# A change to a kernel

A Trainium2 kernel in Tile. Each change is traced through the code before it is run; then its result is given, and at the end why.

## The inputs

From the reference program:

~~~python
D_MODEL = 1024
BATCH = 1
SEQ = 1024
DEPTH = 1
DEC_BATCH = 8
DEC_SEQ = 4
PAST_LEN = 8192
PAGE_SIZE = 128
N_META = 16
D_MIX = 2 * D_MODEL
D_CONV_GRP = D_MODEL
D_SSM = D_MIX - D_CONV_GRP
SSM_HEAD_DIM = 64
SSM_HEADS = D_SSM // SSM_HEAD_DIM
SSM_GROUPS = 2
SSM_STATE = 128
SSM_CONV = 4
CHUNK = 128
CONF_KERNEL = 31
FFN_KERNEL = 3
D_FF = 2816
GN = SSM_GROUPS * SSM_STATE
XBC_DIM = D_SSM + 2 * GN
OFF_Z = 2 * D_CONV_GRP
OFF_XBC = OFF_Z + D_SSM
OFF_DT = OFF_XBC + XBC_DIM
IN_PROJ_DIM = OFF_DT + SSM_HEADS
EPS = 1e-5
kernel_name = "hymba_conformer_ssd_convffn_step"
_first_inputs = setup_inputs
_narrow_inputs = setup_inputs
~~~

The reference program's inputs, by name, type and shape:

~~~text
x_prompt: float32 [1, 1024, 1024]
x_sample: float32 [8, 4, 1024]
state_conf_conv: float32 [1, 8, 30, 1024]
state_xbc_conv: float32 [1, 8, 3, 1536]
state_ssm: float32 [1, 8, 16, 64, 128]
state_ffn_conv: float32 [1, 8, 2, 5632]
meta_tokens: float32 [16, 1024]
norm_mix_g: float32 [1, 1024]
w_in: float32 [1, 1024, 4624]
conf_conv_w: float32 [1, 31, 1024]
conf_conv_b: float32 [1, 1024]
conf_ln_g: float32 [1, 1024]
conf_ln_b: float32 [1, 1024]
ssm_conv_w: float32 [1, 4, 1536]
ssm_conv_b: float32 [1, 1536]
dt_bias: float32 [1, 16]
a_log: float32 [1, 16]
d_skip: float32 [1, 16]
ssm_norm_g: float32 [1, 1024]
w_out: float32 [1, 2048, 1024]
norm_ffn_g: float32 [1, 1024]
w_up: float32 [1, 1024, 5632]
ffn_conv_w: float32 [1, 3, 5632]
ffn_conv_b: float32 [1, 5632]
w_down: float32 [1, 2816, 1024]
norm_final_g: float32 [1024]
~~~

## The kernel

This version passes the check below. Parts that the changes do not touch are left out, as marked.

~~~python
from contextlib import ExitStack, contextmanager
import concourse.bass as bass
import concourse.tile as tile
from concourse import mybir
from concourse._compat import with_exitstack
F = mybir.dt.float32
R = mybir.dt.float32r
AF = mybir.ActivationFunctionType
ALU = mybir.AluOpType
AX = mybir.AxisListType
PSUM = bass.MemoryType.PSUM
P = 128
D = 1024
T = 1072
NP = 1040
NS = 32
NB = 8
KD = 8
FF = 2816
KF = 22
CH = [(0, 358), (358, 358), (716, 356)]
TT = [(128 * j, 128) for j in range(8)] + [(1024, 48)]
EPS = 1e-5
# ... lines 24 to 30 stand in the diff
CG = [(0, 352), (352, 352), (704, 352)]
CHB = 3
XB = 6
HRB = 3
FZB = 1
CRB = 1
HNA0 = True
HNA1 = True
XDA0 = True
XDA1 = True
# ... lines 41 to 46 left out
XO = 2
CONV = 1_000_000
# ... lines 49 to 52 left out
ORDER = ("p0 p1 z1 z0 x10 p2 x8 x0 x2 p3 p4 x6 z2 p5 x3 dt x7 x1 z3 s0 s0 s0 p6 s0 s0 s0 p7 x5 x4 x11 x9 s0 q0 "
         "s0 r0 z4 z7 z6 z5 l l l l l s1 s1 s1 c0 s1 q1 s1 s0 c2 s1 c3 s1 s1 c4 s1 s0 c5 s1 c6 y0 y1 r1 c7")
@with_exitstack
def hybrid_kernel(ctx: ExitStack, tc: tile.TileContext, a: dict, outs: list):
    nc = tc.nc
    (o_yp, o_ys, o_pconf, o_pxbc, o_pssm, o_pffn, o_sconf, o_sxbc, o_sssm, o_sffn) = outs
    w_in, w_out, w_up, w_down = a["w_in"][0], a["w_out"][0], a["w_up"][0], a["w_down"][0]
    @contextmanager
    def prio(p):
        old = tc.cur_priority
        tc.cur_priority = p
        yield
        tc.cur_priority = old
    const = ctx.enter_context(tc.tile_pool(name="const", bufs=1))
    wp = ctx.enter_context(tc.tile_pool(name="wp", bufs=2))
    qa = ctx.enter_context(tc.tile_pool(name="qa", bufs=4))
    qb = ctx.enter_context(tc.tile_pool(name="qb", bufs=2))
    dram = ctx.enter_context(tc.tile_pool(name="dram", bufs=1, space=bass.MemoryType.DRAM))
    ps_mm = ctx.enter_context(tc.tile_pool(name="ps_mm", bufs=PMM, space=PSUM))
    ps_bk = ctx.enter_context(tc.tile_pool(name="ps_bk", bufs=PBK, space=PSUM))
    ps_sm = ctx.enter_context(tc.tile_pool(name="ps_sm", bufs=PSM, space=PSUM))
    h_d = dram.tile([D, T], F, name="h_d")
    ob_d = dram.tile([D, T], F, name="ob_d")
    h2_d = dram.tile([D, T], F, name="h2_d")
    g0_d = dram.tile([FF, 528], F, name="g0_d")
    g1_d = dram.tile([FF, 528], F, name="g1_d")
    x_d = dram.tile([1536, T], F, name="x_d")
    y_d = dram.tile([D, T], F, name="y_d")
    z_d = dram.tile([D, T], F, name="z_d")
    acs_d = dram.tile([160, P], F, name="acs_d")
    e_d = dram.tile([160, P], F, name="e_d")
    def fmv(d):
        return d.rearrange("(k p) t -> p k t", p=P)
    def quad(nm, dt, pool=None):
        return (pool or qa).tile([P, 4, T], dt, tag="Q", name=nm)
    def chunk_tile(nm):
        return chp.tile([P, 358], F, tag="ch", name=nm)
    def bank(nm):
        return ps_bk.tile([P, 512], F, tag="bk", name=nm)
    def mm_bank(nm):
        return ps_mm.tile([P, 512], F, tag="mm", name=nm)
    def small(nm):
        return ps_sm.tile([P, 512], F, tag="sm", name=nm)
    def eo(t):
        return t.rearrange("p (m two) -> p two m", two=2)
# ... lines 98 to 117 left out
    nc.gpsimd.memset(bones[:NS, :NS], 1.0)
    b4 = bones[:NS, :NS].rearrange("p (b t) -> p b t", t=4)
# ... lines 120 to 125 left out
    bsel = const.tile([3 * NS, NB], F, name="bsel")
    for r in range(3):
        nc.gpsimd.tensor_copy(bsel[NS * r:NS * r + NS], bones[:NS, 0:NS:4])
    mhalf = const.tile([P, 1], F, name="mhalf")
    nc.gpsimd.memset(mhalf, -0.5)
    def rsqrt(dst, src, n, w=1):
        nc.vector.tensor_scalar(dst, src, EPS, None, op0=ALU.add)
        nc.gpsimd.tensor_tensor(dst, dst, mhalf[:n].to_broadcast([n, w]), op=ALU.pow)
    i16 = const.tile([32, NH], F, name="i16")
    nc.gpsimd.tensor_tensor(i16, ident[:32, 0:16], ident[:32, 16:32], op=ALU.add)
# ... lines 136 to 139 left out
    dsrc = a["d_skip"][0].rearrange("(j two) -> two j", two=2)
# ... lines 141 to 147 left out
    def chain(ins):
        ins = ins.ins
        if ins.engine in last:
            tc.add_manual_dep(ins, last[ins.engine].name,
                              mybir.DependencyInfo(mybir.DependencyClass.NoSync, mybir.DependencyReason.DATA),
                              reason="order of the start")
        last[ins.engine] = ins
# ... lines 155 to 165 left out
    def load_w(src, kk):
# ... lines 167 to 169 left out
        with prio(URGENT):
# ... lines 171 to 173 left out
    def products(w, kk, mh, ml, ci, chained=False, order=None, tick=None, ch=CH):
        hi, lo = w
        c0, n = ch[ci]
        ps = mm_bank("mm")
        for j, k in enumerate(order or range(kk)):
# ... lines 179 to 196 left out
    sc, sx, sd = ExitStack(), ExitStack(), ExitStack()
    chp = sc.enter_context(tc.tile_pool(name="chp", bufs=CHB))
    pc = sc.enter_context(tc.tile_pool(name="pc", bufs=1))
    uh, ul = qk(u_hi), qk(u_lo)
    def gate(sgs):
        def ev(ci, c0, n, ps):
            sg = chunk_tile("sg")
            with prio(URGENT):
# ... lines 205 to 207 left out
    def glu(i, sgs, gs):
        gb = planes(i)
        def ev(ci, c0, n, ps):
            sg = sgs[ci]
            with prio(URGENT):
                n0 = min(n, NP - c0)
                nc.vector.scalar_tensor_tensor(gb[:, :, 15 + c0 // 2:15 + (c0 + n0) // 2], eo(sg[:, :n0]), 1.0,
                                               eo(ps[:, :n0]), op0=ALU.add, op1=ALU.mult)
                if n0 < n:
                    nc.vector.scalar_tensor_tensor(
                        gs[:, :, 30:34], sg[:, n0:n].rearrange("p (b t) -> p b t", t=4), 1.0,
                        ps[:, n0:n].rearrange("p (b t) -> p b t", t=4), op0=ALU.add, op1=ALU.mult)
        return ev
    def planes(i):
        return gq[i // 4][:, i % 4, :].rearrange("p (two m) -> p two m", two=2)
    with ExitStack() as s0:
        with tc.using_default_side("right"):
            p0 = s0.enter_context(tc.tile_pool(name="p0", bufs=1))
# ... lines 226 to 240 left out
        uf = flat[0][:, T:T + KD * 384].rearrange("p (k t) -> p k t", k=KD)
# ... lines 242 to 248 left out
        rt = [p0.tile([P, 3], F, name=f"rt{g}") for g in range(3)]
        prs = {}
        def square(j):
            n, g = TT[j][1], j // 3
            if j % 3 == 0:
                nc.gpsimd.memset(rt[g], 1.0)
            chain(nc.scalar.activation(junk[:n], xts[j][:n], AF.Square, scale=1.0 / 32,
                                       accum_out=rt[g][:n, j % 3:j % 3 + 1]))
        def turn(j):
            (c0, n), g = TT[j], j // 3
            o = c0 - GR[g][0]
            for q in range(2):
                px = bank("px")
# ... lines 262 to 265 left out
        def rstd(g):
            chain(nc.vector.tensor_scalar(rt[g], rt[g], EPS, None, op0=ALU.add))
            nc.gpsimd.tensor_tensor(rt[g], rt[g], mhalf.to_broadcast([P, 3]), op=ALU.pow)
        def spread(g):
            chain(nc.vector.tensor_tensor(dg, ident.unsqueeze(1).to_broadcast([P, 3, P]),
                                          rt[g].unsqueeze(2).to_broadcast([P, 3, P]), op=ALU.mult))
            prs[g] = small("pr")
            chain(nc.tensor.matmul(prs[g][:, 0:3 * P], ones, dg.rearrange("p a b -> p (a b)"), start=True, stop=True))
        def two(g, i):
# ... lines 275 to 282 left out
        def high(g, i):
            u, hi, lo = two(g, i)
            chain(nc.scalar.copy(hi, u))
        def low(g, i):
            u, hi, lo = two(g, i)
# ... lines 288 to 296 left out
        def load_vectors():
            nc.sync.dma_start(rv[0:31, :], a["conf_conv_w"][0])
            for i, nm in enumerate(("conf_conv_b", "conf_ln_g", "conf_ln_b", "ssm_norm_g", "norm_ffn_g")):
                nc.sync.dma_start(rv[31 + i:32 + i, :], a[nm])
            for h, rx in enumerate(rxs):
# ... lines 302 to 305 left out
        def conv_vectors():
# ... lines 307 to 312 left out
            chain(nc.vector.tensor_tensor(fsum[:, :, 0:15], confv[:, :, 0:30:2], confv[:, :, 1:31:2], op=ALU.add))
# ... lines 314 to 329 left out
        def pair0(ci, i):
            c0, n = CH[ci]
            if i == 0:
                pss[:] = [mm_bank("mm") for _ in range(2)]
# ... lines 334 to 342 left out
        def group(g, between):
# ... lines 344 to 357 left out
            nc.gpsimd.dma_start(fmv(h_d)[:, :, c0:c0 + n], xT[g][:, :, :n])
# ... lines 359 to 375 left out
    with tc.using_default_side("right"):
        px_ = sx.enter_context(tc.tile_pool(name="pxb", bufs=2))
    def in_tile(col, evac):
        gemm(load_w(w_in[:, col:col + P], KD), KD, uh, ul, evac)
    class Rows:
# ... lines 381 to 387 left out
            return self.ex[:, k - self.w:k]
        def flush(self, force=False):
            n = len(self.todo) * self.w
            if not (len(self.todo) == self.cap or force and n):
                return
            with prio(URGENT):
                pe = small("pe")
                nc.tensor.transpose(pe[:n, 0:P], self.ex[:, 0:n], ident)
                er = self.fixed[1] if self.fixed else self.pool.tile([P, P], F, tag="er", name="er", bufs=1)
# ... lines 397 to 407 stand in the diff
            in_tile(D + i * P, gate(sgs))
        gb = planes(i)
        gs = pc.tile([P, NB, 34], F, tag="gs", name="gs", bufs=2) if i else gs0
        st = pc.tile([120, 2, P], F, tag="st", name="st", bufs=2)
        src = a["state_conf_conv"][0].rearrange("b r c -> (b r) c")[:, i * P:(i + 1) * P]
        nc.sync.dma_start(st, src.rearrange("(h r) c -> r h c", h=2))
        pst = small("pst")
        for h in range(2):
            nc.tensor.transpose(pst[:, 120 * h:120 * h + 120], st[:, h, :], ident[:120, :120])
# ... lines 417 to 423 stand in the diff
        with prio(URGENT):
            nc.scalar.activation(eo(ex[:, 0:30]), gb[:, :, 520:535], AF.Copy, scale=0.5)
            nc.scalar.activation(ex[:, 30:62].rearrange("p (b t) -> p b t", t=4), gs[:, :, 30:34], AF.Copy, scale=0.5)
        conf_rows.flush()
        with prio(URGENT + 1):
            cs = pc.tile([P, NS], F, tag="cs", name="cs", bufs=2)
            for h in range(2):
                pr = pc.tile([P, NS // 2, CW], F, tag="pr", name="pr", bufs=1)
                win = bass.AP(tensor=gs.tensor, offset=gs.offset + 136 * h, ap=[gs.ap[0], [34, 4], [1, 4], [1, CW]])
# ... lines 433 to 435 left out
                nc.vector.tensor_reduce(cs[:, 16 * h:16 * h + 16], pr, axis=AX.X, op=ALU.add)
        HP = NP // 2
        with prio(CVP if CVP is not None else tc.cur_priority):
            E, O = gb[:, 0, :], gb[:, 1, :]
            z = pc.tile([P, 536], F, tag="fz", name="fz", bufs=FZB)
            nc.vector.tensor_tensor(z[:, 0:535], O[:, 0:535], E[:, 1:536], op=ALU.add)
# ... lines 442 to 448 left out
            for j in range(1, 16):
                nc.vector.scalar_tensor_tensor(pe_[:, 0:HP + (j < 15)], E[:, j:j + HP + (j < 15)], wv(2 * j),
                                               pe_[:, 0:HP + (j < 15)], op0=ALU.mult, op1=ALU.add)
            for j in range(1, 15):
                nc.vector.scalar_tensor_tensor(po_, O[:, j:j + HP], wv(2 * j + 1), po_, op0=ALU.mult, op1=ALU.add)
            nc.scalar.activation(pz, z[:, 0:HP], AF.Identity, scale=sv(0), bias=sv(16))
            for j in range(1, 16):
                nc.vector.scalar_tensor_tensor(pz, z[:, j:j + HP], sv(j), pz, op0=ALU.mult, op1=ALU.add)
            cg = gq[i // 4][:, i % 4, :]
            ca = cg[:, 0:NP].rearrange("p (m two) -> p m two", two=2)
            nc.vector.tensor_tensor(ca[:, :, 0], pe_[:, 0:HP], po_, op=ALU.add)
            nc.vector.tensor_tensor(pz, pz, pe_[:, 1:HP + 1], op=ALU.subtract)
            nc.vector.tensor_tensor(ca[:, :, 1], pz, po_, op=ALU.subtract)
            nc.vector.tensor_scalar(cg[:, NP:T], cs, confv[:, i, 31:32], None, op0=ALU.add)
    def emit_xbc(j):
        fb = px_.tile([P, 1099], F, tag="fb", name="fb")
        fs = fb[:, 1043:1099].rearrange("p (b t) -> p b t", t=7)
        nc.gpsimd.memset(fb[:, 0:3], 0.0)
        nc.scalar.copy(fs[:, :, 0:3], xbcv[:, j, 0:24].rearrange("p (b r) -> p b r", r=3))
        def ev(ci, c0, n, ps):
            with prio(URGENT):
                n0 = min(n, NP - c0)
                nc.scalar.copy(fb[:, 3 + c0:3 + c0 + n0], ps[:, :n0])
# ... lines 472 to 476 left out
        with prio(URGENT):
            nc.scalar.copy(ex[:, 0:3], fb[:, 3 + 1037:3 + 1040])
            nc.scalar.copy(ex[:, 3:27].rearrange("p (b t) -> p b t", t=3), fs[:, :, 4:7])
        xbc_rows.flush()
        dst = px_.tile([P, 1096], F, tag="xo", name="xo", bufs=XO)
        ds = fb[:, 0:NS].rearrange("p (b t) -> p b t", t=4)
        with prio(XP):
            for k in range(4):
                w = xbcv[:, j, 24 + k:25 + k]
                if k == 0:
                    nc.scalar.activation(dst, fb[:, k:k + 1096], AF.Identity, scale=w, bias=xbcv[:, j, 28:29])
                else:
                    nc.vector.scalar_tensor_tensor(dst, fb[:, k:k + 1096], w, dst, op0=ALU.mult, op1=ALU.add)
# ... lines 490 to 497 stand in the diff
            with prio(URGENT):
# ... lines 499 to 505 stand in the diff
        wd = sp[0].tile([P, KD, 2 * NH], R, name="wdh")
        nc.scalar.copy(wd[:, :, 0:NH], raw)
        nc.vector.tensor_tensor(wd[:, :, NH:], raw, wd[:, :, 0:NH].bitcast(F), op=ALU.subtract)
        dp = sp[0].tile([32, T], F, name="dp")
        for c0, n in CH:
            ps = ps_mm.tile([P, 512], F, tag="mm", name="mm")
            for k in range(KD):
                nc.tensor.matmul(ps[:32, :n], wd[:, k, :], uh(k)[:, c0:c0 + n], start=(k == 0), stop=False)
                nc.tensor.matmul(ps[:32, :n], wd[:, k, :], ul(k)[:, c0:c0 + n], start=False, stop=(k == KD - 1))
# ... lines 515 to 517 left out
        grp = [(128 * c, 128) for c in range(8)] + [(1024, 16), (NP, NS)]
        for c, (c0, n) in enumerate(grp):
            nc.tensor.matmul(pdv[:n, c, :], dp[:, c0:c0 + n], i16, start=True, stop=True)
        q = lambda nm: sp[0].tile([P, 10, NH], F, name=nm)
        x, e, s, s2, pl = q("sx"), cdt, q("s1"), dss, acs
        nc.vector.memset(x, 0.0)
        for sl, n in ((slice(0, 8), 128), (slice(8, 9), 16), (slice(9, 10), NS)):
            w_ = sl.stop - sl.start
            nc.vector.tensor_tensor(x[:n, sl, :], pdv[:n, sl, :],
                                    dtb[:n].unsqueeze(1).to_broadcast([n, w_, NH]), op=ALU.add)
        nc.vector.scalar_tensor_tensor(e, x, -1.0, x, op0=ALU.mult, op1=ALU.min)
        nc.scalar.activation(e, e, AF.Exp)
        nc.vector.tensor_scalar(s, e, 2.0, None, op0=ALU.add)
# ... lines 531 to 535 left out
        for d in (13, 11, 9, 7, 5, 3):
            nc.vector.scalar_tensor_tensor(pl, pl, 1.0 / d, s2, op0=ALU.add, op1=ALU.mult)
        nc.vector.scalar_tensor_tensor(pl, pl, 1.0, s, op0=ALU.add, op1=ALU.mult)
        nc.vector.memset(dts, 0.0)
        for sl, n in ((slice(0, 8), 128), (slice(8, 9), 16), (slice(9, 10), NS)):
            nc.vector.scalar_tensor_tensor(dts[:n, sl, :], x[:n, sl, :], 0.0, pl[:n, sl, :],
                                           op0=ALU.max, op1=ALU.add)
# ... lines 543 to 560 left out
        for nm, dd, fn in (("ar", acs_d, AF.Copy), ("ae", e_d, AF.Exp)):
            dst = sp[0].tile([P, 2, P], F, name=nm)
            nc.scalar.activation(dst[:, 0, :], pc_[:, 0:P], fn)
            nc.scalar.activation(dst[:32, 1, :], pc_[:32, P:2 * P], fn)
            nc.sync.dma_start(dd[0:P, :], dst[:, 0, :])
            nc.sync.dma_start(dd[P:160, :], dst[:32, 1, :])
    hT = [None, None]
    sp = [None]
    left = {}
    def ssd(g, c, t0, L, mask, first=False, sample=False):
        p2 = sp[0]
        hna, xda, xdt_, xde_, rld = ((HNA0, XDA0, XDT0, XDE0, RLD0), (HNA1, XDA1, XDT1, XDE1, RLD1))[g]
        cols = slice(t0, t0 + L)
        hg = 8 * g
        xc = p2.tile([P, 6, P], F, tag="xc", name="xc", bufs=2)
        nc.sync.dma_start(xc[:, 0:4, :L], fmv(x_d)[:, 4 * g:4 * g + 4, cols])
        nc.sync.dma_start(xc[:, 4:6, :L], fmv(x_d)[:, 8 + g:11 + g:2, cols])
        Bf, Cf = xc[:, 4, :L], xc[:, 5, :L]
        pt = bank("ptx")
        for k in range(4):
            nc.tensor.transpose(pt[:L, k * P:(k + 1) * P], xc[:, k, :L], ident)
        xdt = p2.tile([P, 512], F, tag="xdt", name="xdt", bufs=2)
        if sample:
            kept = px_.tile([P, 1099], F, tag="fb", name="kept")
            xde, bt = kept[:NS, 0:512], kept[:NS, 512:640]
# ... lines 586 to 588 left out
        for dst, sc_, dve in ((xdt, dts, xdt_), (xde, dss, xde_)):
            if dve:
                nc.vector.tensor_tensor(h8(dst[:L]), h8(pt[:L]),
                                        sc_[:L, c, hg:hg + 8].unsqueeze(2).to_broadcast([L, 8, 64]), op=ALU.mult)
                continue
            for h in range(8):
                hs = slice(64 * h, 64 * h + 64)
                nc.scalar.activation(dst[:L, hs], pt[:L, hs], AF.Copy, scale=sc_[:L, c, hg + h:hg + h + 1])
# ... lines 597 to 603 left out
        if not first:
            for s in range(2):
                nc.sync.dma_start(
                    et[64 * s:64 * s + 64, :, :L],
                    e_d[16 * c + hg:16 * c + hg + 8, 0:L].rearrange("(j two) l -> two j l", two=2)[s]
# ... lines 609 to 611 left out
        elif not first:
            po = v4(bank("po"))
            for q in range(4):
                nc.tensor.matmul(po[:, q, :L], hT[g][:, q * P:(q + 1) * P], Cf, start=True, stop=True)
        pd = v4(bank("pd"))
        for q2 in range(2):
            h0 = hg + 4 * q2
            ab = p2.tile([P, 4, P], F, tag="ab", name="ab", bufs=3)
            nc.sync.dma_start(ab[:L, :, :L], acs_d[16 * c + h0:16 * c + h0 + 4, 0:L].partition_broadcast(L))
            for h in range(4):
                av, sv = ab[:L, h, :L], acs[:L, c, h0 + h:h0 + h + 1]
# ... lines 623 to 626 left out
            nc.scalar.activation(ab[:L, :, :L], ab[:L, :, :L], AF.Exp, scale=1.0 if rld else -1.0)
            nc.vector.tensor_tensor(ab[:L, :, :L], ab[:L, :, :L],
                                    cbm[:L, :L].unsqueeze(1).to_broadcast([L, 4, L]), op=ALU.mult)
            for q in (2 * q2, 2 * q2 + 1):
                for s in range(2):
                    hh = 2 * q + s
                    nc.tensor.matmul(pd[64 * s:64 * s + 64, q, :L], xdt[:L, 64 * hh:64 * hh + 64],
                                     ab[:L, hh - 4 * q2, :L], start=True, stop=True)
        src = pd
        if not first:
            if sample:
                keep = kept[:, 640:640 + 4 * NB].rearrange("p (q b) -> p q b", b=NB)
                nc.vector.tensor_copy(keep, et[:, :, 3:NS:4])
                left[g] = (keep, xde, bt)
            nc.vector.tensor_tensor(et[:, :, :L], po[:, :, :L], et[:, :, :L], op=ALU.mult)
            nc.vector.tensor_tensor(et[:, :, :L], pd[:, :, :L], et[:, :, :L], op=ALU.add)
            src = et
        if xda:
            for q in range(4):
                nc.scalar.activation(xc[:, q, :L], xc[:, q, :L], AF.Copy, scale=dbc[:, 4 * g + q:4 * g + q + 1])
            nc.vector.tensor_tensor(et[:, :, :L], src[:, :, :L], xc[:, 0:4, :L], op=ALU.add)
        for q in range(0 if xda else 4):
            nc.vector.scalar_tensor_tensor(et[:, q, :L], xc[:, q, :L], dbc[:, 4 * g + q:4 * g + q + 1],
                                           src[:, q, :L], op0=ALU.mult, op1=ALU.add)
        if not sample:
            pst = bank("pst")
# ... lines 653 to 656 left out
            else:
                if hna:
                    for h in range(8):
                        hs = slice(64 * h, 64 * h + 64)
                        nc.scalar.activation(hn[:, hs], hT[g][:, hs], AF.Copy, scale=cdt[:, c, hg + h:hg + h + 1])
# ... lines 662 to 664 left out
                nc.vector.tensor_tensor(hn, pst, hn, op=ALU.add)
            hT[g] = hn
        zt = p2.tile([P, 4, P], F, tag="zt", name="zt", bufs=2)
        nc.sync.dma_start(zt[:, :, :L], fmv(z_d)[:, 4 * g:4 * g + 4, cols])
        y = et[:, :, :L]
        nc.vector.tensor_tensor(y, y, zt[:, :, :L], op=ALU.mult)
        nc.scalar.activation(zt[:, :, :L], y, AF.Square)
        pn = small("pn")
        zs = p2.tile([P, P], F, tag="cbm", name="zs", bufs=2)
        nc.vector.tensor_reduce(zs[:, :L], zt[:, :, :L].rearrange("p q l -> p l q"), axis=AX.X, op=ALU.add)
        nc.tensor.matmul(pn[:L, 0:1], zs[:, :L], ones_g, start=True, stop=True)
        rt = p2.tile([P, 1], F, tag="rt", name="rt")
        rsqrt(rt[:L], pn[:L, 0:1], L)
        rs = p2.tile([P, P], F, tag="rs", name="rs", bufs=2)
# ... lines 679 to 691 stand in the diff
        po = v4(bank("pos"))
        for b in range(NB):
            h0 = sample_h0(g, b, (sp[0], "ab"))
            hts = sp[0].tile([P, 4, P], F, tag="xdt", name="h0T", bufs=2)
            ph = bank("ph")
            for q in range(4):
                nc.tensor.transpose(ph[:, q * P:(q + 1) * P], h0[:, q, :], ident)
            nc.scalar.copy(hts.rearrange("p q n -> p (q n)"), ph)
            for q in range(4):
                nc.tensor.matmul(po[:, q, 4 * b:4 * b + 4], hts[:, q, :], Cf[:, 4 * b:4 * b + 4],
                                 start=True, stop=True)
        return po
    def sample_states(g):
        dec, xde, bt = left[g]
        def stack(t, f, rows):
            h1, h2, lo = [t[NS * r:NS * r + NS] for r in rows]
            nc.scalar.copy(h1, f)
            nc.scalar.copy(h2, f)
            nc.vector.tensor_tensor(lo, f, h1.bitcast(F), op=ALU.subtract)
        rr = px_.tile([P, 1099], R, tag="fb", name="rr")
        x3, t3, b3 = rr[:, 0:512], rr[:, 512:640], rr[:, 640:896].rearrange("p (b n) -> p b n", n=P)
        stack(x3, xde[:NS], (0, 2, 1))
        stack(t3, bt[:NS], (0, 1, 2))
        for b0 in range(0, NB, 2):
            nc.vector.tensor_tensor(b3[:3 * NS], t3[:3 * NS].bitcast(F).unsqueeze(1).to_broadcast([3 * NS, 2, P]),
                                    bsel[:, b0:b0 + 2].unsqueeze(2).to_broadcast([3 * NS, 2, P]), op=ALU.mult)
            phs = [bank("phs") for _ in range(2)]
            for q in range(4):
# ... lines 720 to 738 stand in the diff
        yield lambda: ssd(g, 8, 1024, 16, tri)
        yield lambda: ssd_state_out(g)
# ... lines 741 to 751 stand in the diff
                pts.append(pt)
            mv = p2.tile([P, 4], F, tag="mv", name="mv", bufs=2)
            nc.vector.bn_aggr(mv[:n, 0:2], bs[:n])
            rsqrt(mv[:n, 2:3], mv[:n, 1:2], n)
            nc.vector.scalar_tensor_tensor(mv[:n, 3:4], mv[:n, 0:1], -1.0, mv[:n, 2:3],
                                           op0=ALU.mult, op1=ALU.mult)
            cn = p2.tile([P, D], F, tag="cn", name="cn", bufs=2)
            for h in range(2):
                cv = cn[:n, 512 * h:512 * h + 512]
                if h < CND:
                    nc.vector.tensor_scalar(cv, pts[h][:n], mv[:n, 2:3], mv[:n, 3:4], op0=ALU.mult, op1=ALU.add)
                else:
                    nc.scalar.activation(cv, pts[h][:n], AF.Identity, scale=mv[:n, 2:3], bias=mv[:n, 3:4])
            cns.append(cn)
        for q in range(4):
            pb = bank("pb").rearrange("p (k c) -> p k c", k=2)
            for k in range(2):
                kk = 2 * q + k
                for (o, n), cn in zip(parts, cns):
                    nc.tensor.transpose(pb[:, k, o:o + n], cn[:n, kk * P:(kk + 1) * P], ident[:n, :n])
                nc.scalar.activation(cf[kk // 4][:, kk % 4, b0:b0 + w], pb[:, k, 0:w], AF.Silu,
                                     scale=confv[:, kk, 32:33], bias=confv[:, kk, 33:34])
            if q % 2:
                c = cf[q // 2][:, :, b0:b0 + w]
                hi = c_hi[q // 2][:, :, b0:b0 + w]
                (nc.vector.tensor_copy if HID else nc.scalar.copy)(hi, c)
                nc.vector.tensor_tensor(c_lo[q // 2][:, :, b0:b0 + w], c, hi.bitcast(F), op=ALU.subtract)
    c_hi, c_lo, y_hi, y_lo = [], [], [], []
    def row_tile(nm):
        return px_.tile([P, 1096], F, tag="xo", name=nm, bufs=XO)[:, 0:T]
    def split_y(p, g, tiles):
        c0, n = HALF[p]
        for k in range(4 * g, 4 * g + 4):
            t = tiles()
            nc.sync.dma_start(t[:, :2 * n], y_d[k * P:(k + 1) * P, c0:c0 + 2 * n])
            sg = confv[:, k, 34:35]
            nc.scalar.activation(y_hi[p][:, k, :], t[:, :2 * n], AF.Copy, scale=sg)
            nc.vector.scalar_tensor_tensor(y_lo[p][:, k, :], t[:, :2 * n], sg, y_hi[p][:, k, :].bitcast(F),
                                           op0=ALU.mult, op1=ALU.subtract)
    def y_quads(p, pool):
# ... lines 792 to 797 stand in the diff
        nc.sync.dma_start(hr[:, F0:T], h_d[rows, F0:T])
        def ev(ci, c0, n, ps):
# ... lines 800 to 806 stand in the diff
        rf = tiles()[:20, :]
        cc = slice(t0 * P, (t0 + nt) * P)
        nc.sync.dma_start(rf[0:16, :nt * P], a["state_ffn_conv"][0].rearrange("b r c -> (b r) c")[:, cc])
        nc.sync.dma_start(rf[16:19, :nt * P], a["ffn_conv_w"][0][:, cc])
        nc.sync.dma_start(rf[19:20, :nt * P], a["ffn_conv_b"][:, cc])
        def turn():
            pv = small("pv")
            for k in range(nt):
# ... lines 815 to 822 stand in the diff
    for it, item in enumerate(items):
        kind = item[0]
        if kind == "p":
            emit_pair(int(item[1:]))
        elif kind == "x":
            emit_xbc(int(item[1:]))
        elif kind == "z":
            emit_z(int(item[1:]))
        elif kind == "d":
            with tc.using_default_side("right"), tc.tile_pool(name="pdt", bufs=1) as sp[0], prio(URGENT + 3):
                emit_dt()
            with tc.using_default_side("right"):
                sp[0] = sd.enter_context(tc.tile_pool(name="ssd", bufs=1))
# ... lines 836 to 838 left out
        elif kind == "q":
            ssd(int(item[1:]), 9, NP, NS, btri, sample=True)
        elif kind == "r":
            sample_states(int(item[1:]))
        elif kind == "l":
            if not c_hi:
                sc.close()
                lnp = lns.enter_context(tc.tile_pool(name="pln", bufs=1))
                c_hi.extend(quad(f"c_hi{i}", R) for i in range(2))
                c_lo.extend(quad(f"c_lo{i}", R) for i in range(2))
            with prio(LNP if LNP is not None else tc.cur_priority):
                ln_part(lnp, gq, *lblocks.pop(0))
            if not lblocks:
                lns.close()
                pfv = ctx.enter_context(tc.tile_pool(name="pfv", bufs=1))
                ffnv = pfv.tile([P, 44, 20], F, name="ffnv")
        elif item == "c0":
            first2 = [out_c(m) for m in range(2)]
            for ci in range(3):
                for w, ev in first2:
                    gemm(w, KD, qk(c_hi), qk(c_lo), ev, (ci,), CHO)
        elif kind == "c":
            w, ev = out_c(int(item[1:]))
            gemm(w, KD, qk(c_hi), qk(c_lo), ev, ch=CHO)
        elif kind == "y":
            g = int(item[1:])
# ... lines 865 to 891 stand in the diff
    H[1] = quad("H1", F, qb).rearrange("p k t -> p (k t)")[:, :8 * 528].rearrange("p (k t) -> p k t", k=8)
    tq.append(quad("tq4", R, qb))
    slots = [(q, i) for q in tq for i in range(4)]
    moving = [{}, {}]
    def put(p, nm, pair):
        n = HALF[p][1]
        for hl, (q, i) in enumerate(pair):
            off = 4 * 266 * i
            moving[p][nm, hl] = q.rearrange("p k t -> p (k t)")[:, off:off + 4 * n].rearrange("p (k t) -> p k t", k=4)
    for j, nm in enumerate(("B11", "B21", "B22", "T2", "T1", "T3", "T4")):
        put(0, nm, slots[2 * j:2 * j + 2])
# ... lines 903 to 914 left out
    tick.after = False
    class Rstd:
        def __init__(self, p, ab):
            self.n = HALF[p][1]
            self.ab = ab
            self.rt = rts[ab]
            self.cut = [(o, min(P, self.n - o)) for o in range(0, self.n, P)]
        def sums(self):
            o0, rt = self.ab * self.n, self.rt
            with prio(URGENT):
                pn = small("pn")
                nc.vector.memset(rt, 1.0)
                for i, (o, w) in enumerate(self.cut):
                    chain(nc.tensor.matmul(pn[:w, i:i + 1], sq[:, o0 + o:o0 + o + w], ones_d, start=True, stop=True))
                for i, (o, w) in enumerate(self.cut):
                    nc.vector.tensor_scalar(rt[:w, i:i + 1], pn[:w, i:i + 1], EPS, None, op0=ALU.add)
                nc.gpsimd.tensor_tensor(rt, rt, mhalf.to_broadcast([P, 3]), op=ALU.pow)
        def spread(self):
            o0, rt = self.ab * self.n, self.rt
            with prio(URGENT):
                pr = small("pr")
                for i, (o, w) in enumerate(self.cut):
                    dg = dgs[i % 2]
                    nc.vector.tensor_scalar(dg[:w, :w], ident[:w, :w], rt[:w, i:i + 1], None, op0=ALU.mult)
                    chain(nc.tensor.matmul(pr[:, o:o + w], ones[:w, :], dg[:w, :w], start=True, stop=True))
                nc.scalar.copy(rsb[:, o0:o0 + self.n], pr[:, :self.n])
    def split(p, nm, src):
        hi, lo = moving[p][nm, 0], moving[p][nm, 1]
        nc.scalar.copy(hi, src)
        nc.vector.tensor_tensor(lo, src, hi.bitcast(F), op=ALU.subtract)
    def blocks(p):
        n, h = HALF[p][1], H[p]
        return h[:, 0:4, 0:n], h[:, 0:4, n:2 * n], h[:, 4:8, 0:n], h[:, 4:8, n:2 * n]
    def prepare(p):
        n, h = HALF[p][1], H[p]
# ... lines 950 to 954 left out
        for nm, b in (("B21", 2), ("B12", 1), ("B22", 3)):
            split(p, nm, blocks(p)[b])
# ... lines 957 to 963 left out
        split(p, "T1", b11)
        sub(b21, b21, b22)
        split(p, "T3", b12)
        split(p, "T4", b21)
    turns = []
    def out_y(p):
        c0, n = HALF[p]
        ch = [(0, n), (n, n)]
        yk = lambda l: (lambda k: l[p][:, k, :])
# ... lines 973 to 981 stand in the diff
                cs = slice(ci * n, ci * n + n)
# ... lines 983 to 989 stand in the diff
                if last_m:
# ... lines 991 to 997 stand in the diff
                    if m:
                        nc.vector.tensor_tensor(sq[:, cs], sq[:, cs], t[:, cs], op=ALU.add)
            if p == 0:
                if m in (0, 2):
                    split_y(1, m // 2, lambda: tmp_tile("yt"))
                elif m > 2:
                    turns.append(ffn_rows_in(8 * (m - 3), lambda: tmp_tile("rf")))
            if m > 3 and p == 0 or turns and p == 1:
                turns.pop(0)()
            if p == 1 and m == 0:
                turns.append(ffn_rows_in(40, lambda: tmp_tile("rf")))
# ... lines 1009 to 1015 left out
    for nm, j in (("B11", 14), ("T4", 16), ("T3", 18), ("B21", 20), ("B22", 22), ("T2", 24), ("T1", 26)):
        put(1, nm, slots[j:j + 2])
    put(1, "B12", slots[18:20])
    ys.close()
    pf = fs_.enter_context(tc.tile_pool(name="pf", bufs=1, reuse_waits="tile"))
# ... lines 1021 to 1026 left out
    sums = shared[:, 0:KD * P].rearrange("p (k c) -> p k c", c=P)
    halves = [0]
    def unit(src, kk=KD, pool=None):
# ... lines 1030 to 1035 left out
        with prio(URGENT):
# ... lines 1037 to 1041 left out
    def pair_weights(i):
        r1, r2 = [load_raw(w_up[:, c:c + P], KD, None if i % 2 == 0 else spare[:, KD * P * j:KD * P * (j + 1)])
                  for j, c in enumerate((i * P, (KF + i) * P))]
        a11, a12, a21, a22 = r1[:, 0:4, :], r1[:, 4:8, :], r2[:, 0:4, :], r2[:, 4:8, :]
        s1, s2 = sums[:, 0:4, :], sums[:, 4:8, :]
        u1 = unit(r1)
        with prio(URGENT):
            nc.vector.tensor_tensor(s1, a21, a22, op=ALU.add)
            nc.vector.tensor_tensor(s2, s1, a11, op=ALU.subtract)
        u2 = unit(sums)
        with prio(URGENT):
            nc.vector.tensor_tensor(a21, a11, a21, op=ALU.subtract)
        u3 = unit(r2)
        with prio(URGENT):
# ... lines 1056 to 1058 left out
    def block(w, p, ps, st, mv, start):
        hi, lo = w[st]
        bh, bl = moving[p][mv, 0], moving[p][mv, 1]
        n = HALF[p][1]
# ... lines 1063 to 1067 left out
    def places(p, t):
        fb = fbs[p][t]
        if p == 0:
            return [[(fb[:, 0:266], slice(0, 266))], [(fb[:, 266:532], slice(0, 266))]]
        smp = fb[:, 498:546].rearrange("p (b t) -> p b t", t=6)[:, :, 2:6]
        return [[(fb[:, 2:266], slice(0, 264))], [(fb[:, 266:498], slice(0, 232)), (smp, slice(232, 264))]]
    def like(dst, src):
        return src.rearrange("p (b t) -> p b t", t=4) if len(dst.shape) == 3 else src
    def snapshot(ps, pl):
        with prio(URGENT):
            for dst, c in pl:
                nc.scalar.copy(dst, like(dst, ps[:, c]))
    def classic(i, p, ws):
        for t, (a1, a2) in enumerate(ws):
            for j in range(2):
                ps = (bank if t else mm_bank)("C")
# ... lines 1084 to 1087 left out
    def stage(i, p, w):
        X, Y, Z = {}, {}, {}
        g, v = places(p, 0), places(p, 1)
        def add(ps, pl):
            with prio(URGENT):
                for dst, c in pl:
                    nc.vector.tensor_tensor(dst, like(dst, ps[:, c]), dst, op=ALU.add)
        def first():
            X[0] = bank("X")
            block(w, p, X[0], "A11", "B11", True)
        def middle():
            snapshot(X[0], g[0])
            Y[0] = mm_bank("Y")
            block(w, p, Y[0], "A12", "B21", True)
            add(Y[0], g[0])
            block(w, p, X[0], "S2", "T2", False)
            snapshot(X[0], g[1])
            Z[0] = mm_bank("Z")
# ... lines 1106 to 1108 left out
            add(Z[0], v[1])
        def end():
# ... lines 1111 to 1113 left out
            add(Z[0], g[1])
            finish_stage(i, p)
        return first, middle, end
    def finish_stage(i, p):
        nj = 530 if p == 0 else 544
        if p == 0:
            for t in range(2):
                dst = fbs[1][t][:, 0:2] if i else carry[:, t, :]
                nc.scalar.copy(dst, fbs[0][t][:, 530:532])
# ... lines 1123 to 1136 left out
        j0 = 2 if p == 0 else 0
        cg, cv = cgs[p][:, 0:nj], cvs[p][:, 0:nj]
        for t, co in ((0, cg), (1, cv)):
            fb, m = fbs[p][t], i + t * KF
            nc.scalar.activation(co[:, j0:nj], fb[:, j0:nj], AF.Identity, scale=ffnv[:, m, 16:17],
                                 bias=ffnv[:, m, 19:20])
            for k in range(1, 3):
                nc.vector.scalar_tensor_tensor(co[:, j0:nj], fb[:, k + j0:k + nj], ffnv[:, m, 16 + k:17 + k],
                                               co[:, j0:nj], op0=ALU.mult, op1=ALU.add)
        nc.scalar.activation(cg[:, j0:nj], cg[:, j0:nj], AF.Silu)
# ... lines 1147 to 1161 stand in the diff
    classic(1, 0, ws[1])
    classic(1, 1, ws[1])
    classic(0, 1, ws[0])
    combine(1)
    spare = quad("spare", F, qb).rearrange("p k t -> p (k t)")
    KP = [(0, 8), (8, 8), (16, 6)]
    def g_tiles(c):
        n = CG[c][1]
        pools = [qa] * 4 if c % 2 == 0 else [qb, qb, qa2, qa2]
        qs = [quad(f"g{c}_{i}", R, pl).rearrange("p k t -> p (k t)") for i, pl in enumerate(pools)]
        return [lambda k, w=1, h=h: qs[2 * (k // 12) + h][:, (k % 12) * n:(k % 12 + w) * n] for h in range(2)]
    def load_g(c, g, k, raw):
        c0, n = CG[c]
        rv = raw.rearrange("p (k t) -> p k t", k=2)
        for d, o in ((g0_d, 0), (g1_d, 528)):
# ... lines 1177 to 1183 left out
    for i in range(2, KF):
        w = pair_weights(i)
        for p in range(2):
# ... lines 1187 to 1190 left out
            if (i, p) == (KF - 1, 1):
                g = g_tiles(0)
                for j, k in enumerate(range(0, KF, 2)):
# ... lines 1194 to 1198 left out
    fs_.close()
    pb_ = ctx.enter_context(tc.tile_pool(name="pb", bufs=1, reuse_waits="tile"))
    gf = pb_.tile([P, D], F, name="gf")
    nc.sync.dma_start(gf, a["norm_final_g"].partition_broadcast(P))
    def down(c, g, after):
        c0, n = CG[c]
# ... lines 1205 to 1207 left out
        for m in range(KD):
            h = pb_.tile([P, 352], F, tag="hc", name="hc", bufs=12)
            nc.sync.dma_start(h, h2_d[m * P:(m + 1) * P, 16 + c0:16 + c0 + n])
            ps = (mm_bank if m % 2 else bank)("mmd")
# ... lines 1212 to 1218 left out
            with prio(URGENT):
                nc.vector.tensor_tensor(h, ps[:, :n], h, op=ALU.add)
# ... lines 1221 to 1228 left out
    def final_norm(c, hc, j, banks):
        o, n = [(0, 128), (128, 128), (256, 96)][j]
        yt = pb_.tile([P, D], F, tag="yt", name="yt", bufs=2)
        ss = pb_.tile([P, 4], F, tag="ss", name="ss", bufs=4)
        pts = []
        for h in range(2):
            pt = banks("pty")
            for k in range(4):
                nc.tensor.transpose(pt[:n, k * P:(k + 1) * P], hc[4 * h + k][:, o:o + n], ident)
            nc.scalar.activation(yt[:n, 512 * h:512 * h + 512], pt[:n], AF.Square, scale=1.0 / 32,
                                 accum_out=ss[:n, h:h + 1])
            pts.append(pt)
        nc.vector.tensor_tensor(ss[:n, 2:3], ss[:n, 0:1], ss[:n, 1:2], op=ALU.add)
        rsqrt(ss[:n, 3:4], ss[:n, 2:3], n)
        for h in range(2):
            hs = slice(512 * h, 512 * h + 512)
# ... lines 1245 to 1252 stand in the diff
    after = []
    for c in range(3):
        hc, g = down(c, g, after)
        after = [lambda c=c, hc=hc, j=j, b=b: final_norm(c, hc, j, b) for j, b in enumerate((bank, small, bank))]
    for fn in after:
        fn()
_INS = ["x_prompt", "x_sample", "state_conf_conv", "state_xbc_conv", "state_ssm", "state_ffn_conv", "meta_tokens",
        "norm_mix_g", "w_in", "conf_conv_w", "conf_conv_b", "conf_ln_g", "conf_ln_b", "ssm_conv_w", "ssm_conv_b",
        "dt_bias", "a_log", "d_skip", "ssm_norm_g", "w_out", "norm_ffn_g", "w_up", "ffn_conv_w", "ffn_conv_b",
        "w_down", "norm_final_g"]
_OUTS = [(1, 1024, 1024), (8, 4, 1024), (1, 1, 30, 1024), (1, 1, 3, 1536), (1, 1, 16, 64, 128), (1, 1, 2, 5632),
         (1, 8, 30, 1024), (1, 8, 3, 1536), (1, 8, 16, 64, 128), (1, 8, 2, 5632)]
def kernel(**inputs):
# ... lines 1266 to 1276 left out
    outs = [nc.dram_tensor(f"out_{i}_dram", shape, _mybir.dt.float32, kind="ExternalOutput").ap()
            for i, shape in enumerate(_OUTS)]
# ... lines 1279 to 1282 left out
~~~

## The check

Each version is built for the chip and then run in the instruction-level simulator with its race detector on. The run must end, and the outputs must be finite and agree with the reference within bounds. A version can fail by a data race, a semaphore race, a deadlock, NaN or inf, wrong values, a read of memory that it has not written, or a refusal by the build. The simulator fills memory that was never written with NaN and refuses most reads of bytes that still belong to an earlier tile. Tile gives a tile its slot at its first write; tiles of one tag take their slots in the order in which the code first writes them, while other ready work may be reordered; a deadlock over slots is found when the kernel is built.

## Change 1, to the kernel above

~~~diff
--- before.py
+++ after.py
@@ -24,7 +24,7 @@
 CW = 31
 NH = 16
 URGENT = 1
-CND, HID = 0, False
+CND, HID = 1, False
 F0 = 12
 CHO = [(F0, 354), (F0 + 354, 354), (F0 + 708, 352)]
 HALF = [(F0, 266), (F0 + 532, 264)]
@@ -397,11 +397,12 @@
                 nc.scalar.copy(er[:n, :], pe[:n, 0:P])
             for j, dsts in enumerate(self.todo):
                 for dst, r0, r1 in dsts:
-                    nc.sync.dma_start(dst, er[j * self.w + r0:j * self.w + r1, :])
+                    nc.gpsimd.dma_start(dst, er[j * self.w + r0:j * self.w + r1, :])
             self.todo = []
     conf_rows, xbc_rows = Rows(px_, "c", 2, 62), Rows(px_, "x", 3, 27)
-    with prio(CONV):
-        nc.gpsimd.dma_start(o_sconf[0][:, 0:26, :], a["state_conf_conv"][0][:, 4:30, :])
+    def old_rows(ins):
+        with tc.issue_after(ins.ins):
+            nc.gpsimd.dma_start(o_sconf[0][:, 0:26, :], a["state_conf_conv"][0][:, 4:30, :])
     def emit_pair(i):
         sgs = []
         if i:
@@ -417,7 +418,9 @@
         nc.scalar.activation(gs[:, :, 0:30], pst[:, 0:240].rearrange("p (b r) -> p b r", r=30), AF.Copy, scale=2.0)
         if i:
             nc.gpsimd.memset(gb[:, :, 0:15], 0.0)
-            nc.gpsimd.memset(gb[:, :, 535:536], 0.0)
+            ins = nc.gpsimd.memset(gb[:, :, 535:536], 0.0)
+            if i == 3:
+                old_rows(ins)
             in_tile(i * P, glu(i, sgs, gs))
         cc = slice(i * P, (i + 1) * P)
         ex = conf_rows.slot([(o_pconf[0, 0][:, cc], 0, 30), (o_sconf[0][:, 26:30, cc], 30, 62)])
@@ -490,8 +493,8 @@
             cs = bass.AP(tensor=dst.tensor, offset=dst.offset + 1043, ap=[dst.ap[0], [7, NB], [1, 4]])
             nc.scalar.activation(dst[:, 0:NP], dst[:, 0:NP], AF.Silu)
             nc.scalar.activation(ds, cs, AF.Silu)
-            nc.sync.dma_start(x_d[j * P:(j + 1) * P, 0:NP], dst[:, 0:NP])
-            nc.sync.dma_start(x_d[j * P:(j + 1) * P, NP:T], fb[:, 0:NS])
+            nc.scalar.dma_start(x_d[j * P:(j + 1) * P, 0:NP], dst[:, 0:NP])
+            nc.scalar.dma_start(x_d[j * P:(j + 1) * P, NP:T], fb[:, 0:NS])
     def emit_z(j):
         zt = px_.tile([P, 1096], F, tag="xo", name="zo", bufs=XO)[:, 0:T]
         def ev(ci, c0, n, ps):
@@ -499,7 +502,7 @@
                 nc.scalar.copy(zt[:, c0:c0 + n], ps[:, :n])
         in_tile(2 * D + j * P, ev)
         nc.scalar.activation(zt, zt, AF.Silu)
-        nc.sync.dma_start(z_d[j * P:(j + 1) * P, :], zt)
+        nc.scalar.dma_start(z_d[j * P:(j + 1) * P, :], zt)
     def emit_dt():
         raw = sp[0].tile([P, KD, NH], F, name="wdr")
         nc.sync.dma_start(raw, w_in[:, 4608:4624].rearrange("(k p) c -> p k c", p=P))
@@ -679,13 +682,13 @@
         nc.scalar.activation(rs[:L, :L], ident[:L, :L], AF.Copy, scale=rt[:L])
         nc.tensor.matmul(pn[:, P:P + L], ones[:L, :], rs[:L, :L], start=True, stop=True)
         nc.vector.tensor_tensor(y, y, pn[:, P:P + L].unsqueeze(1).to_broadcast([P, 4, L]), op=ALU.mult)
-        nc.sync.dma_start(fmv(y_d)[:, 4 * g:4 * g + 4, cols], y)
+        nc.gpsimd.dma_start(fmv(y_d)[:, 4 * g:4 * g + 4, cols], y)
     def sample_h0(g, b, place):
         pool, tag = place
         if tag == "ab":
             h0 = pool.tile([P, 4, P], F, tag=tag, name="h0", bufs=3)
         else:
-            h0 = pool.tile([P, 2 * HALF[0][1]], F, tag=tag, name="h0")[:, 0:512].rearrange("p (q n) -> p q n", n=P)
+            h0 = pool.tile([P, 4 * 266], F, tag=tag, name="h0", bufs=3)[:, 0:512].rearrange("p (q n) -> p q n", n=P)
         nc.sync.dma_start(h0, a["state_ssm"][0, b, 8 * g:8 * g + 8].rearrange("(q two) p n -> (two p) q n", two=2))
         return h0
     def sample_off(g, Cf):
@@ -720,19 +723,19 @@
                 nc.tensor.matmul(phs[q // 2][:, 256 * (q % 2):256 * (q % 2) + 256], x3[:3 * NS, q * P:(q + 1) * P],
                                  b3[:3 * NS], start=True, stop=True)
             for b in range(b0, b0 + 2):
-                h0 = sample_h0(g, b, (pyt, "yt") if g else (sp[0], "ab"))
+                h0 = sample_h0(g, b, (pw, "tmp") if g else (sp[0], "ab"))
                 for q in range(4):
                     o = 256 * (q % 2) + P * (b - b0)
                     nc.vector.scalar_tensor_tensor(h0[:, q, :], h0[:, q, :], dec[:, q, b:b + 1],
                                                    phs[q // 2][:, o:o + P], op0=ALU.mult, op1=ALU.add)
-                nc.sync.dma_start(o_sssm[0, b, 8 * g:8 * g + 8].rearrange("(q two) p n -> (two p) q n", two=2), h0)
+                nc.gpsimd.dma_start(o_sssm[0, b, 8 * g:8 * g + 8].rearrange("(q two) p n -> (two p) q n", two=2), h0)
     def ssd_state_out(g):
         ph = bank("ph")
         for q in range(4):
             nc.tensor.transpose(ph[:, q * P:(q + 1) * P], hT[g][:, q * P:(q + 1) * P], ident)
         hs = sp[0].tile([P, 4, P], F, tag="zt", name="hs", bufs=2)
         nc.scalar.copy(hs.rearrange("p q n -> p (q n)"), ph)
-        nc.sync.dma_start(o_pssm[0, 0, 8 * g:8 * g + 8].rearrange("(q two) p n -> (two p) q n", two=2), hs)
+        nc.gpsimd.dma_start(o_pssm[0, 0, 8 * g:8 * g + 8].rearrange("(q two) p n -> (two p) q n", two=2), hs)
     def ssd_group(g):
         for c in range(8):
             yield lambda c=c: ssd(g, c, 128 * c, 128, tri, first=(c == 0))
@@ -741,11 +744,12 @@
     def ln_part(p2, cf, b0, w):
         cns = []
         parts = [(o, min(P, w - o)) for o in range(0, w, P)]
-        for o, n in parts:
+        for i, (o, n) in enumerate(parts):
+            pool = mm_bank if b0 < 512 and i == 0 else bank
             bs = p2.tile([P, 2, 6], F, tag="bs", name="bs", bufs=2)
             pts = []
             for h in range(2):
-                pt = bank("pt")
+                pt = pool("pt")
                 for k in range(4):
                     nc.tensor.transpose(pt[:n, k * P:(k + 1) * P], cf[h][:, k, b0 + o:b0 + o + n], ident)
                 nc.vector.bn_stats(bs[:n, h, :], pt[:n])
@@ -792,6 +796,9 @@
         for lst, nm in ((y_hi, "y_hi"), (y_lo, "y_lo")):
             q = quad(nm, R, pool)
             lst.append(q.rearrange("p k t -> p (k t)")[:, :16 * HALF[p][1]].rearrange("p (k t) -> p k t", k=8))
+    def load_hr(p, m):
+        c0, n = HALF[p]
+        nc.sync.dma_start(H[p][:, m, 0:2 * n], ob_d[m * P:(m + 1) * P, c0:c0 + 2 * n])
     def out_c(m):
         hr = row_tile("hr")
         rows = slice(m * P, (m + 1) * P)
@@ -800,7 +807,7 @@
             with prio(URGENT):
                 nc.vector.tensor_tensor(hr[:, c0:c0 + n], ps[:, :n], hr[:, c0:c0 + n], op=ALU.add)
             if ci == 2:
-                nc.sync.dma_start(ob_d[rows, F0:T], hr[:, F0:T])
+                nc.gpsimd.dma_start(ob_d[rows, F0:T], hr[:, F0:T])
         return load_w(w_out[0:D, rows], KD), ev
     def ffn_rows_in(t0, tiles):
         nt = min(8, 44 - t0)
@@ -815,8 +822,20 @@
                 nc.tensor.transpose(pv[:, 20 * k:20 * k + 20], rf[:, k * P:(k + 1) * P], ident[:20, :20])
             nc.scalar.copy(ffnv[:, t0:t0 + nt, :].rearrange("p k c -> p (k c)"), pv[:, 0:20 * nt])
         return turn
+    fs_, ys = ExitStack(), ExitStack()
+    def open_out():
+        nonlocal shared, rts, pw, sqt
+        pq = fs_.enter_context(tc.tile_pool(name="pq", bufs=1))
+        shared = pq.tile([P, 2 * 532], F, name="shared")
+        rts = [pq.tile([P, 3], F, name=f"rt{i}") for i in range(2)]
+        pw = ys.enter_context(tc.tile_pool(name="pw", bufs=1, reuse_waits="tile"))
+        sqt = pw.tile([P, 532], F, name="sqt")
+        H[0] = pw.tile([P, KD, 532], F, name="H0")
+    H = [None, None]
+    shared = rts = pw = sqt = None
+    tmp_tile = lambda nm: pw.tile([P, 4 * 266], F, tag="tmp", name=nm, bufs=3)
     lblocks = [(256 * j, 256) for j in range(4)] + [(1024, 48)]
-    lns, yts = ExitStack(), ExitStack()
+    lns = ExitStack()
     items = ORDER.split()
     last_ssd = max(i for i, t in enumerate(items) if t[0] in "sq")
     first_y = None
@@ -865,27 +884,18 @@
             if first_y is None:
                 first_y = g
                 y_quads(0, qb)
-                pyt = yts.enter_context(tc.tile_pool(name="pyt", bufs=3))
-            split_y(0, g, lambda: pyt.tile([P, 2 * HALF[0][1]], F, tag="yt", name="yt"))
+                open_out()
+                for m in range(KD):
+                    load_hr(0, m)
+            split_y(0, g, lambda: tmp_tile("yt"))
         if it == last_ssd:
             assert not work[0] and not work[1]
             sd.close()
     sx.close()
     with tc.using_default_side("right"):
         qa2 = ctx.enter_context(tc.tile_pool(name="qa2", bufs=2, reuse_waits="tile"))
-    yts.close()
-    fs_ = ExitStack()
-    pq = fs_.enter_context(tc.tile_pool(name="pq", bufs=1))
-    shared = pq.tile([P, 2 * 532], F, name="shared")
     rsb, sq = shared[:, 0:532], shared[:, 532:1064]
     dgs = [bones, btri]
-    rts = [pq.tile([P, 3], F, name=f"rt{i}") for i in range(2)]
-    ys = ExitStack()
-    pw = ys.enter_context(tc.tile_pool(name="pw", bufs=1, reuse_waits="tile"))
-    hrs = [pw.tile([P, 532], F, name=f"hr{i}") for i in range(2)]
-    sqt = pw.tile([P, 532], F, name="sqt")
-    H = [pw.tile([P, KD, 532], F, name="H0"), None]
-    tmp_tile = lambda nm: pw.tile([P, 4 * 266], F, tag="tmp", name=nm, bufs=2)
     korder = [(k + 4 * first_y) % 8 for k in range(8)]
     MB = ("B11", "B21", "T2", "T1", "B12", "T3", "B22", "T4")
     tq = [quad(f"tq{i}", R) for i in range(4)]
@@ -973,9 +983,10 @@
         if p == 0:
             y_quads(1, qa2)
         for m in range(KD):
-            hr = hrs[m % 2]
-            nc.sync.dma_start(hr[:, :2 * n], ob_d[m * P:(m + 1) * P, c0:c0 + 2 * n])
             w = load_w(w_out[D:2 * D, m * P:(m + 1) * P], KD)
+            if p:
+                for i in {0: (0, 1, 2), KD - 2: (), KD - 1: ()}.get(m, (m + 2,)):
+                    load_hr(p, i)
             t = sqt if m else sq
             last_m = m == KD - 1
             for ci in range(2):
@@ -983,7 +994,7 @@
                 ps = products(w, KD, yk(y_hi), yk(y_lo), ci, order=korder, ch=ch, tick=tick)
                 hv = H[p][:, m, cs]
                 with prio(URGENT):
-                    nc.vector.tensor_tensor(hv, ps[:, :n], hr[:, cs], op=ALU.add)
+                    nc.vector.tensor_tensor(hv, ps[:, :n], hv, op=ALU.add)
                     if last_m:
                         nc.scalar.activation(t[:, cs], hv, AF.Square)
                         nc.vector.tensor_tensor(sq[:, cs], sq[:, cs], t[:, cs], op=ALU.add)
@@ -991,7 +1002,7 @@
                     r = Rstd(p, ci)
                     pending.extend([[6, r.sums], [8, r.spread]] if ci == 0 else [[2, r.sums], [9, r.spread]])
             cs = slice(0, 2 * n)
-            nc.sync.dma_start(h2_d[m * P:(m + 1) * P, c0:c0 + 2 * n], H[p][:, m, cs])
+            nc.gpsimd.dma_start(h2_d[m * P:(m + 1) * P, c0:c0 + 2 * n], H[p][:, m, cs])
             if not last_m:
                 with prio(URGENT):
                     nc.scalar.activation(t[:, cs], H[p][:, m, cs], AF.Square)
@@ -1147,15 +1158,15 @@
         rows = slice(i * P, (i + 1) * P)
         if p == 0:
             nc.vector.tensor_tensor(cv[:, 2:530], cv[:, 2:530], cg[:, 2:530], op=ALU.mult)
-            nc.sync.dma_start(g0_d[rows, :], cv[:, 2:530])
+            nc.gpsimd.dma_start(g0_d[rows, :], cv[:, 2:530])
         else:
             nc.vector.tensor_tensor(cv[:, 0:496], cv[:, 0:496], cg[:, 0:496], op=ALU.mult)
             of = lambda c: c[:, 498:544 + 2].rearrange("p (b t) -> p b t", t=6)[:, :, 0:4]
             sm = cg[:, 0:NS].rearrange("p (b t) -> p b t", t=4)
             cs = [bass.AP(tensor=c.tensor, offset=c.offset + 498, ap=[c.ap[0], [6, NB], [1, 4]]) for c in (cv, cg)]
             nc.vector.tensor_tensor(sm, cs[0], cs[1], op=ALU.mult)
-            nc.sync.dma_start(g1_d[rows, 0:496], cv[:, 0:496])
-            nc.sync.dma_start(g1_d[rows, 496:528], cg[:, 0:NS])
+            nc.gpsimd.dma_start(g1_d[rows, 0:496], cv[:, 0:496])
+            nc.gpsimd.dma_start(g1_d[rows, 496:528], cg[:, 0:NS])
     ws = [[tile_weights(i * P, pool), tile_weights((KF + i) * P, pool)] for i, pool in ((0, wp), (1, pf))]
     classic(0, 0, ws[0])
     prepare(1)
@@ -1245,8 +1256,9 @@
             nc.vector.scalar_tensor_tensor(yt[:n, hs], pts[h][:n], ss[:n, 3:4], gf[:n, hs],
                                            op0=ALU.mult, op1=ALU.mult)
         r0 = 352 * c + o
+        dma = nc.gpsimd if c < 2 else nc.sync
         if r0 + n <= 1024:
-            nc.sync.dma_start(o_yp[0, r0:r0 + n, :], yt[:n])
+            dma.dma_start(o_yp[0, r0:r0 + n, :], yt[:n])
         else:
             nc.sync.dma_start(o_yp[0, r0:1024, :], yt[:1024 - r0])
             nc.sync.dma_start(o_ys.rearrange("b t d -> (b t) d"), yt[1024 - r0:n])
~~~

### Trace

1. Hunks, in order.
- `CND` goes 0 to 1: in `ln_part`, half 0 is normalised on VectorE.
- `Rows.flush` stores move from the sync queue to the gpsimd queue. The `o_sconf` row copy moves into `old_rows`, called at pair 3.
- `emit_xbc` and `emit_z` stores (`x_d`, `z_d`) move to the scalar queue.
- The `ssd` `y_d` store, the `o_sssm` store and the `o_pssm` store move to gpsimd. `sample_h0` and `sample_states(1)` use `pw` tag "tmp" with bufs=3 instead of `pyt`.
- `ln_part` takes `mm_bank` for the first part when `b0 < 512`.
- `load_hr` is new. It reads `ob_d` rows of block m straight into `H[p][:, m, :]`. The `out_c` store goes to gpsimd.
- `open_out` opens `pq` and `pw` at the first "y" item; `yts`, `pyt` and `hrs` go.
- The "y" item gains `for m in range(KD): load_hr(0, m)`.
- In `out_y`, the `hr` load goes; `load_hr` is issued only `if p`; the add becomes in place on `hv`.
- Stores to `h2_d`, `g0_d`, `g1_d` and part of `o_yp` move to gpsimd.

2. `CND = 1`: `nc.vector.tensor_scalar(cv, pts[h][:n], mv[:n, 2:3], mv[:n, 3:4], op0=ALU.mult, op1=ALU.add)`. There is one PSUM tensor input, two `[P,1]` scalars of one dtype, and an SBUF output. The Trainium skill's PSUM page limits VectorE to one PSUM tensor input, and pointer scalars do not count. The operands are legal, and x·rstd − mean·rstd equals what the Identity activation gives.

3. Does `issue_after` bind a legal pair? `ins` is the gpsimd memset of `gb[:, :, 535:536]` for i=3, and the new DMA sits on the same engine. "p3" occurs once in `ORDER`, so the copy is issued once. `o_sconf` rows 0:26 are disjoint from rows 26:30 of `conf_rows.slot`. Nothing is lost here.

4. Queue moves: each moved store has equal element counts on both sides and is F to F, so neither a cast nor a transpose ties it to one queue. `y_d`, `x_d`, `z_d` and `ob_d` are Tile DRAM tiles, so a reader traced after the writer gets a semaphore wait whichever queue issues the store. That protection depends on trace order, which matters in step 8.

5. PSUM banks in `ln_part`: for `b0 = 0` and 256, part 0 takes two `mm_bank` tiles and part 1 two `bank` tiles. `pair0` in the passing code already holds two from `ps_mm` at once, so two fit. Each part's `pts` are read before the next block's. No cycle follows from the printed lines.

6. Names and space. `open_out` is called in the item loop after `H = [None, None]` and the `shared = rts = pw = sqt = None` line, and its `nonlocal` names are locals of `hybrid_kernel`. Before padding, `pw` per partition was 2·2128 + 2128 + 17024 + 2·4256 = 31920 bytes; now it is 2128 + 17024 + 3·4256 = 31920. Before padding, the total is equal. It now coexists with `px_` rather than with `qa2`. `sd` closes at the last "s" or "q" item, the `s1` before `c6`, hence before `y0`. Part of the rest of `px_` is left out, so the total at `y0` cannot be formed; its printed fb, xo and er tags take 8792 + 8768 + 512 bytes before padding against the 34304 of `qa2`.

7. "tmp" slots: `split_y(0, 0)` takes four tiles one after another over three slots, and each is finished by its activation and `scalar_tensor_tensor` before the fourth is needed. Then `split_y(0, 1)` takes four, and `sample_states(1)` eight of 4·266·4 = 4256 bytes, each used up to its store. Every tile's release depends only on earlier work, so the rotation advances.

8. Who writes `ob_d` before `load_hr(0, m)` reads it? The tail of `ORDER` is `c0 ... c2 ... c3 ... c4 ... c5 s1 c6 y0 y1 r1 c7`.
- `c0` runs `out_c(0)` and `out_c(1)`, storing rows 0:256.
- `c2` to `c6` store rows 256:896.
- `y0` finds `first_y is None`, calls `open_out()`, then loops m = 0..7 over `load_hr(0, m)`.
- m=0 reads `ob_d[0:128, 12:544]`: written by `c0`. A middle trip, m=4, reads rows 512:640: written by `c4`. The last trip, m=7, reads `ob_d[896:1024, 12:544]`.
- Rows 896:1024 are stored only by `out_c(7)`, `nc.gpsimd.dma_start(ob_d[rows, F0:T], hr[:, F0:T])`, created by item `c7`, three items after `y0`.

9. Can anything put `c7` first? `ORDER` is not in the diff, and the loop is `for it, item in enumerate(items)`. Tile derives dependencies from the traced order: the m=7 load precedes the store, so the pair gets a write-after-read edge, which holds the store behind the load. Reordering of ready work cannot reverse it. Could another line reload block 7? In `out_y`, `load_hr` is guarded by `if p:`, and for p=0 the old load after `c7` is removed. The printed lines hold no second load of `H[0][:, 7, :]`. `ob_d` is a fresh DRAM tile and no other printed writer reaches those rows. So the DMA reads 128 × 532 words that were never written, which the simulator fills with NaN.

10. What follows: at m=7 of `out_y(0)`, `tensor_tensor(hv, ps[:, :n], hv, op=ALU.add)` adds NaN, then `Square` into `sq`, then `Rstd` spreads it over every column of the half. The effect is certain and not masked.

11. The p=1 loads: m=0 loads blocks 0, 1, 2; m=1 loads 3; m=5 loads 7; m=6 and m=7 load none. All eight blocks are covered once, each before its `hv` add, and after `c7`. That half is sound.

12. The remaining stores (`h2_d`, `g0_d`, `g1_d`, `o_yp`) change queue only and keep source and destination; their readers are traced later.

13. Weighing: the one fault found is the hoisted read of `ob_d` rows 896:1024 before item `c7` writes them. It is present on every schedule, and because Tile orders that read before the write, it should not appear as a race. The first event is the read of never-written memory; NaN downstream is its consequence and the nearest other label. The version is expected to fail as a read of unwritten memory.

Verdict before the run: it reads memory that it has not written, or goes out of bounds (chance of passing: 4 in 100).

### Result

The version produced NaN or inf.

~~~text
NonfiniteError: ob_d_79 has 68096 nan elements, 100%
~~~

## Trying a fix

Steps 8 and 9 found it. The message's 68096 is 128 · 532, one `load_hr(0, m)` source, all NaN: `ob_d` rows 896:1024, block 7. That load must be traced after item `c7`; the other seven may stay at `y0`.

~~~diff
--- before.py
+++ after.py
@@ -886,5 +886,5 @@
                 y_quads(0, qb)
                 open_out()
-                for m in range(KD):
+                for m in range(KD - 1):
                     load_hr(0, m)
             split_y(0, g, lambda: tmp_tile("yt"))
@@ -892,4 +892,5 @@
             assert not work[0] and not work[1]
             sd.close()
+    load_hr(0, KD - 1)
     sx.close()
     with tc.using_default_side("right"):
~~~

Blocks 0 to 6 are stored by `c0` to `c6` before `y0`; block 7 is now loaded once, after the item loop and before its add in `out_y(0)`, so Tile makes the load wait for the `c7` store. No tile or byte is added: `H[0]` is already open. The remaining risk is a second fault hidden by the NaN, in the moved queues or the three "tmp" slots, which the trace found sound. Chance of passing: 88 in 100.

The patched version passed the check.

The run confirms that seven loads may stay at `y0` and that block 7's load belongs behind item `c7`; the patched version was not run on a chip. The patch cures the fault: the read now waits for its writer. It gives up only the early issue of that one load; the other seven stay hoisted. The moved queues, the `mm_bank` tiles and the "tmp" slots passed together, and none was tested alone.

## Why change 1 failed

Tile takes dependencies in traced order, so a read traced before its write gets no wait for that write. The item order stands in `ORDER`, and the stated check fills memory that was never written with NaN. Before the change the load stood in `out_y`, which the printed code reaches only after the item loop. A chip would be harmed too: block 7 would take whatever the DRAM held as its residual (not run).

The trace in hindsight. Steps 8 and 9 decided it: the order `y0 y1 r1 c7` against the store in `out_c(7)`, and Tile's edge running from the read to the write. Two statements missed. Step 6 says that `pw` coexists with `px_` "rather than with `qa2`", but `qa2` is opened while `pw` still holds `H[0]`, and `out_y(0)` then calls `y_quads(1, qa2)`, so `pw` coexists with `px_` and later with `qa2`. Step 13 and the verdict chose the label of a read of unwritten memory, where the run was labelled NaN or inf, which step 13 named only as the nearest other label; the mechanism is the same. The message reports the NaN at `ob_d` itself, so the spread in step 10 was not reached in that run. Step 6 left the total at `y0` open because lines are left out; the build accepted it.

To carry over. When a load is moved earlier in the traced order, compare the bytes that each trip reads with the writes traced before it; a load traced before its writer gets no wait for it.
